# A change to a kernel

A Trainium2 kernel in Tile. Each change is traced through the code before it is run; then its result is given, and at the end why.

## The inputs

From the reference program:

~~~python
D_MODEL = 1024
BATCH = 1
SEQ = 2048
DEPTH = 1
D_INNER = D_MODEL
HEAD_DIM = 64
N_HEADS = D_INNER // HEAD_DIM
N_MIXERS = 2
GRID_W = 64
NA_ROWS = 8
NA_COLS = 16
NA_QBLOCK = 16
NA_KBLOCK = NA_QBLOCK + NA_COLS
DIL_PAIRS = ((128, 1), (512, 4), (2048, 16))
N_DIL_GROUPS = len(DIL_PAIRS)
RMS_EPS = 1e-6
NEG_INF = -1e30
kernel_name = "hybrid_natten_dilated_encoder"
_drawn_inputs = setup_inputs
def setup_inputs(seed: int = 0) -> dict:
    key = jax.random.key(seed)
    ks = jax.random.split(key, 10)
    f32 = jnp.float32
    n_in_a = 4 * D_INNER
    n_in_b = (3 * N_DIL_GROUPS + 1) * D_INNER
    return {
        "x": jax.random.normal(ks[0], (BATCH, SEQ, D_MODEL), f32),
        "norm_0": 1.0 + 0.02 * jax.random.normal(ks[1], (D_MODEL,), f32),
        "w_in_0": jax.random.normal(ks[2], (D_MODEL, n_in_a), f32) * D_MODEL ** -0.5,
        "rpb_0": 0.02 * jax.random.normal(ks[3], (N_HEADS, 2 * NA_ROWS - 1, 2 * NA_COLS - 1), f32),
        "w_out_0": jax.random.normal(ks[4], (D_INNER, D_MODEL), f32) * D_INNER ** -0.5,
        "norm_1": 1.0 + 0.02 * jax.random.normal(ks[5], (D_MODEL,), f32),
        "w_in_1": jax.random.normal(ks[6], (D_MODEL, n_in_b), f32) * D_MODEL ** -0.5,
        "w_out_1": jax.random.normal(ks[7], (D_INNER, D_MODEL), f32) * D_INNER ** -0.5,
        "norm_f": 1.0 + 0.02 * jax.random.normal(ks[8], (D_MODEL,), f32),
    }
def setup_inputs(seed=0):
    import zlib
    import numpy as np
    out = dict(_drawn_inputs(seed))
    spreads = {}
    factors = {'norm_0': 8.0, 'rpb_0': 24.106, 'norm_f': 8.985}
    for name, (base, spread) in spreads.items():
        noise = np.random.default_rng([zlib.crc32(name.encode()), seed]).standard_normal(out[name].shape)
        drawn = base * np.exp(spread * noise) if base else spread * noise
        out[name] = __import__('jax').numpy.asarray(drawn.astype(out[name].dtype))
    for name, factor in factors.items():
        out[name] = (out[name] * factor).astype(out[name].dtype)
    return out
~~~

## The kernel

This version passes the check below.

~~~python
from contextlib import ExitStack
import numpy as np
import concourse.bass as bass
import concourse.tile as tile
from concourse import mybir
from concourse._compat import with_exitstack
from concourse.masks import make_identity
F32 = mybir.dt.float32
F32R = mybir.dt.float32r
BF16 = mybir.dt.bfloat16
I32 = mybir.dt.int32
AF = mybir.ActivationFunctionType
OP = mybir.AluOpType
PSUM = bass.MemoryType.PSUM
DRAM = bass.MemoryType.DRAM
S, D, H, HD = 2048, 1024, 16, 64
ROWS, GW, KH, KW = 32, 64, 8, 16
NK = D // 128
NU = 4 * D // 256
NP = H // 2
RPB_ROWS, RPB_W = 26, 32
EPS = 1e-6
NEG = -1e30
KEY_ROWS = [(0, 11), (4, 19), (12, 27), (20, 32)]
KEY_COLS = [(0, 24), (8, 40), (24, 56), (40, 64)]
ROW_TYPE = [0, 1, 1, 2]
COL_TYPE = [0, 1, 1, 2]
TYPE_ROWS = [(0, 11), (-4, 11), (-4, 8)]
TYPE_COLS = [(0, 24), (-8, 24), (-8, 16)]
MASK_N = [[(u1 - u0) * (v1 - v0) for v0, v1 in TYPE_COLS] for u0, u1 in TYPE_ROWS]
MASK_ALL = sum(sum(n) for n in MASK_N)
KINDS = {"q": 0, "k": 4, "v": 8, "g": 12}
def mask_table():
    out = []
    for t, (u0, u1) in enumerate(TYPE_ROWS):
        T = (0, 1, 3)[t]
        for c, (v0, v1) in enumerate(TYPE_COLS):
            C = (0, 1, 3)[c]
            qr = T * 8 + np.arange(8)[:, None, None, None]
            qc = C * 16 + np.arange(16)[None, :, None, None]
            kr = T * 8 + np.arange(u0, u1)[None, None, :, None]
            kc = C * 16 + np.arange(v0, v1)[None, None, None, :]
            rs = np.clip(qr - KH // 2, 0, ROWS - KH)
            cs = np.clip(qc - KW // 2, 0, GW - KW)
            ok = (kr >= rs) & (kr < rs + KH) & (kc >= cs) & (kc < cs + KW)
            out.append(np.where(ok, 0.0, NEG).astype(np.float32).reshape(128, -1))
    return np.concatenate(out, axis=1)
def blocks(T):
    r0, r1 = KEY_ROWS[T]
    out = []
    for g in range(r0 // 4, (r1 + 3) // 4):
        halves = [h for h in range(2) if abs(2 * T + h - g) <= 1]
        out.append((g, 4 * g - r0, min(4, r1 - 4 * g), halves[0] * 64, len(halves) * 64))
    return out
@with_exitstack
def build(ctx, tc, x, xt, wg, rpb, w_out, n0, nf, masks, out):
    nc = tc.nc
    ctx.enter_context(tc.manual_schedule())
    dram = ctx.enter_context(tc.tile_pool(name="dram", bufs=1, space=DRAM))
    q_hi = [dram.tile([128, S], F32, name=f"q_hi{p}") for p in range(NP)]
    q_lo = [dram.tile([128, S], F32, name=f"q_lo{p}") for p in range(NP)]
    k_hi = [dram.tile([128, S], F32, name=f"k_hi{p}") for p in range(NP)]
    k_lo = [dram.tile([128, S], F32, name=f"k_lo{p}") for p in range(NP)]
    sgd = [dram.tile([128, S], F32, name=f"sgd{p}") for p in range(NP)]
    vd = [dram.tile([2, 4, GW, 8, 128], F32, name=f"vd{u}") for u in range(4)]
    ogd = [dram.tile([128, NP, 512], F32, name=f"ogd{T}") for T in range(4)]
    def pool(name, bufs):
        p = ctx.enter_context(tc.tile_pool(name=name, bufs=bufs))
        return lambda shape, dt, nm: p.tile(shape, dt, name=nm, tag=name)
    one = ctx.enter_context(tc.tile_pool(name="one", bufs=1))
    xs = pool("xs", 32)
    wp = pool("wp", 8)
    raw = pool("raw", 6)
    kp = pool("kp", 4)
    qp = pool("qp", 4)
    vp = pool("vp", 6)
    sp = pool("sp", 2)
    xp = pool("xp", 4)
    pa = pool("pa", 2)
    mp = pool("mp", 8)
    ep = pool("ep", 4)
    ev = pool("ev", 8)
    rbp = pool("rbp", 4)
    dgp = pool("dgp", 1)
    tiny = ctx.enter_context(tc.tile_pool(name="tiny", bufs=6))
    banks = ctx.enter_context(tc.tile_pool(name="banks", bufs=8, space=PSUM))
    def bank(n, name):
        return banks.tile([128, n], F32, name=name, tag="bank")
    ident = one.tile([128, 128], F32, name="ident")
    make_identity(nc, ident)
    ones = one.tile([128, 128], F32, name="ones")
    nc.vector.memset(ones, 1.0)
    mk = one.tile([128, MASK_ALL], BF16, name="mk")
    rt = one.tile([128, 16], F32, name="rt")
    g0 = one.tile([128, NK], F32, name="g0")
    acc = one.tile([128, 512], F32, name="acc")
    nc.sync.dma_start(g0, n0)
    def rsqrt(y, m, n):
        h = tiny.tile([128, 8], I32, name="h")[:, :n]
        a = tiny.tile([128, 8], F32, name="a")[:, :n]
        nc.vector.tensor_scalar(h, m.bitcast(I32), 1, None, op0=OP.arith_shift_right)
        nc.vector.tensor_scalar(y.bitcast(I32), h, -1, 0x5F3759DF, op0=OP.mult, op1=OP.add)
        for _ in range(3):
            nc.vector.tensor_tensor(a, y, y, OP.mult)
            nc.vector.scalar_tensor_tensor(a, a, -0.5, m, op0=OP.mult, op1=OP.mult)
            nc.vector.scalar_tensor_tensor(y, a, 1.5, y, op0=OP.add, op1=OP.mult)
    def load_masks():
        nc.sync.dma_start(mk, masks)
    hh, hl = {}, {}
    rb = {}
    raws, wh, wl = {}, {}, {}
    woh, wol = {}, {}
    def load_item(it):
        kind, a, b = it
        if kind in "tr":
            return
        t = raw([128, 512], F32, "raw")
        raws[it] = t
        if kind in "xs":
            nc.sync.dma_start(t, xt[a * 128:(a + 1) * 128, b * 512:(b + 1) * 512])
        elif kind == "w":
            u = a[0]
            nc.sync.dma_start(t.rearrange("p (k c) -> p k c", c=256), wg[u, :, 2 * b:2 * b + 2, :])
        else:
            nc.sync.dma_start(t, w_out[a * 128:(a + 1) * 128, b * 512:(b + 1) * 512])
    def square(k, t, c):
        if k == 0:
            nc.scalar.activation(acc, t, AF.Square)
        else:
            sq = ev([128, 512], F32, "sq")
            nc.scalar.activation(sq, t, AF.Square)
            (nc.vector if k % 2 or c == 0 else nc.gpsimd).tensor_tensor(acc, acc, sq, OP.add)
    def use_item(it):
        kind, a, b = it
        if kind == "t":
            return stats(b)
        if kind == "r":
            return spread_rstd(b)
        t = raws.pop(it)
        if kind == "x":
            h, l = xs([128, 512], F32R, "hh"), xs([128, 512], F32R, "hl")
            hh[a, b], hl[a, b] = h, l
            nc.scalar.activation(h, t, AF.Copy, scale=g0[:, a:a + 1])
            nc.vector.scalar_tensor_tensor(l, t, g0[:, a:a + 1], h.bitcast(F32), op0=OP.mult, op1=OP.subtract)
            if b < 2:
                square(a, t, b)
        elif kind == "s":
            square(a, t, b)
        elif kind == "w":
            if b % 2 == 0:
                wh[a, b // 2] = wp([128, 4, 256], F32R, "wh")
                wl[a, b // 2] = wp([128, 4, 256], F32R, "wl")
            t = t.rearrange("p (k c) -> p k c", c=256)
            s = slice(b % 2 * 2, b % 2 * 2 + 2)
            h, l = wh[a, b // 2], wl[a, b // 2]
            nc.scalar.activation(h[:, s], t, AF.Copy)
            (nc.gpsimd if b % 2 and state["half"] > 0 else nc.vector).tensor_tensor(l[:, s], t, h[:, s].bitcast(F32), OP.subtract)
        else:
            h, l = xs([128, 512], F32R, "woh"), xs([128, 512], F32R, "wol")
            woh[a, b], wol[a, b] = h, l
            nc.scalar.activation(h, t, AF.Copy)
            (nc.gpsimd if b else nc.vector).tensor_tensor(l, t, h.bitcast(F32), OP.subtract)
    dgs = {}
    def stats(c):
        p = bank(16, "prt")
        for i in range(4):
            nc.tensor.matmul(p[:, i:i + 1], acc[:, i * 128:(i + 1) * 128], ones[:, :1], start=True, stop=True)
        m = tiny.tile([128, 8], F32, name="m")[:, :4]
        nc.vector.tensor_scalar(m, p[:, :4], 1.0 / D, EPS, op0=OP.mult, op1=OP.add)
        rsqrt(rt[:, 4 * c:4 * c + 4], m, 4)
        dg = dgs[c] = dgp([128, 512], F32, "dg")
        for i in range(4):
            nc.vector.tensor_scalar(dg[:, i * 128:(i + 1) * 128], ident, rt[:, 4 * c + i:4 * c + i + 1], None,
                                    op0=OP.mult)
    def spread_rstd(c):
        p = bank(512, "prb")
        nc.tensor.matmul(p, ones, dgs.pop(c), start=True, stop=True)
        rb[c] = rbp([128, 512], F32, "rb")
        nc.scalar.activation(rb[c], p, AF.Copy)
    halves = []
    for ph in range(2):
        cs = (2 * ph, 2 * ph + 1)
        for j in range(4):
            first, last = j == 0, j == 3
            us = [(k, j) for k in "kqvg"]
            groups = [us[:2], us[2:3], us[3:]] if first else ([us[:1], us[1:2], us[2:]] if last else [[u] for u in us])
            for g in groups:
                for c in cs:
                    halves += [(k, j, ph, c) for k, j in g]
    last_use = {}
    for n, (k, j, ph, c) in enumerate(halves):
        last_use["w", (KINDS[k] + j, ph)] = n
        last_use["x", c] = n
    end = len(halves)
    extra = {("q", 1, 1): [("s", b, 2) for b in range(NK)],
             ("v", 1, 1): [("t", 0, 2)],
             ("g", 1, 1): [("r", 0, 2)],
             ("k", 2, 1): [("s", b, 3) for b in range(NK)],
             ("q", 2, 1): [("t", 0, 3)],
             ("v", 2, 1): [("r", 0, 3)]}
    items, seen = [], set()
    for n, (k, j, ph, c) in enumerate(halves):
        a = (KINDS[k] + j, ph)
        wi = [("w", a, b) for b in range(4)] if a not in seen else []
        xi = [("x", b, c) for b in range(NK)] if c not in seen else []
        seen |= {a, c}
        if n == 0:
            for b in range(4):
                items += [wi[b], xi[2 * b], xi[2 * b + 1]]
        else:
            items += [("t", 0, 0)] if c == 1 and xi else []
            items += xi + wi if ph else wi + xi
            if n == 4:
                items += [("t", 0, 1)]
        if ph == 0 and (k, j, c) in extra:
            items += extra[k, j, c]
    items += [("o", a, b) for b in range(2) for a in range(NK)]
    AHEAD = 5
    state = dict(used=0, loaded=0, half=-1, done_halves=0)
    def may_use(it):
        kind, a, b = it
        d = state["done_halves"]
        if kind == "w":
            live = {i[1] for i in items[:state["used"]] if i[0] == "w" and last_use["w", i[1]] >= d}
            return a in live or len(live) < 2
        if kind == "x":
            return sum(last_use["x", i] >= d for i in {i[2] for i in items[:state["used"]] if i[0] == "x"} - {b}) < 2
        if kind == "o":
            return last_use["x", 2 + b] < d
        return True
    def load_ahead():
        while state["loaded"] < min(len(items), state["used"] + AHEAD):
            load_item(items[state["loaded"]])
            state["loaded"] += 1
    def consume(n):
        for _ in range(n):
            load_ahead()
            if state["used"] == len(items) or not may_use(items[state["used"]]):
                return
            it = items[state["used"]]
            state["used"] += 1
            use_item(it)
    def need(it):
        while it in items[state["used"]:]:
            before = state["used"]
            consume(1)
            assert state["used"] > before, (it, items[state["used"]])
    def tiled(t):
        return t.rearrange("p (r C c) -> p C r c", r=8, c=16)
    def blocked(t):
        return t.rearrange("p (C r c) -> p C r c", r=8, c=16)
    pending = []
    clock = [0.0]
    later = []
    def store(key, lag, f):
        n = len(later)
        while n and later[n - 1][0] > clock[0] + lag:
            n -= 1
        later.insert(n, (clock[0] + lag, key, f))
    def due(n):
        clock[0] += n
        while later and later[0][0] <= clock[0]:
            later.pop(0)[2]()
    written = set()
    def must(*keys):
        assert all(k in written for k in keys), keys
        for n in range(len(later) - 1, -1, -1):
            if later[n][1] in keys:
                for _ in range(n + 1):
                    later.pop(0)[2]()
                break
    def flush(c):
        if c not in rb:
            spread_rstd(c)
        while pending:
            pending.pop(0)()
    def evac(kind, hp, c, p):
        while sum(e[1][0] in "kqg" for e in later) > 1:
            later.pop(0)[2]()
        s = slice(c * 512, c * 512 + 512)
        tmp = ev([128, 512], F32, "tmp")
        if kind == "k":
            nc.vector.tensor_tensor(tmp, p, rb[c], OP.mult)
        else:
            nc.vector.tensor_tensor(blocked(tmp), tiled(p), tiled(rb[c]), OP.mult)
        if kind == "g":
            sg = ev([128, 512], F32, "sg")
            nc.scalar.activation(sg, tmp, AF.Tanh, scale=0.5)
            nc.vector.scalar_tensor_tensor(sg, sg, 1.0, tmp, op0=OP.add, op1=OP.mult)
            written.add(("g", hp, c))
            store(("g", hp, c), 12, lambda: nc.sync.dma_start(sgd[hp][:, s], sg))
            return
        hi = ev([128, 512], F32R, "hi")
        lo = ev([128, 512], F32R, "lo")
        if kind == "q":
            nc.scalar.activation(hi, tmp, AF.Copy, scale=HD ** -0.5)
            nc.vector.scalar_tensor_tensor(lo, tmp, HD ** -0.5, hi.bitcast(F32), op0=OP.mult, op1=OP.subtract)
        else:
            nc.scalar.activation(hi, tmp, AF.Copy)
            nc.gpsimd.tensor_tensor(lo, tmp, hi.bitcast(F32), OP.subtract)
        dh, dl = (q_hi, q_lo) if kind == "q" else (k_hi, k_lo)
        written.add((kind, hp, c))
        store((kind, hp, c), 12, lambda: (nc.sync.dma_start(dh[hp][:, s], hi.bitcast(F32)),
                                          nc.sync.dma_start(dl[hp][:, s], lo.bitcast(F32))))
    def group(w, a, c):
        p = bank(512, "pp")
        cols = slice(a * 128, a * 128 + 128)
        for k in range(NK):
            if k in (3, 6):
                consume(1)
            nc.tensor.matmul(p, wh[w, k // 4][:, k % 4, cols], hh[k, c], start=(k == 0), stop=False)
            yield 1
            nc.tensor.matmul(p, wh[w, k // 4][:, k % 4, cols], hl[k, c], start=False, stop=False)
            yield 1
            nc.tensor.matmul(p, wl[w, k // 4][:, k % 4, cols], hh[k, c], start=False, stop=(k == NK - 1))
            yield 1
        return p
    def group_v(w, t):
        c, o = divmod(t, 4)
        o = slice(o * 128, o * 128 + 128)
        p = bank(256, "pv")
        for k in range(NK):
            h, l = wh[w, k // 4][:, k % 4], wl[w, k // 4][:, k % 4]
            nc.tensor.matmul(p, hh[k, c][:, o], h, start=(k == 0), stop=False)
            yield 0.53
            nc.tensor.matmul(p, hh[k, c][:, o], l, start=False, stop=False)
            yield 0.53
            nc.tensor.matmul(p, hl[k, c][:, o], h, start=False, stop=(k == NK - 1))
            yield 0.53
        v = ev([128, 256], F32, "v")
        nc.scalar.activation(v, p, AF.Copy, scale=rt[:, t:t + 1])
        dst = vd[w[0] - 8].rearrange("h r c g d -> g (r c) h d")[t // 2, t % 2 * 128:t % 2 * 128 + 128]
        written.add(("v", w[0] - 8, t))
        store(("v", w[0] - 8, t), 8, lambda: nc.sync.dma_start(dst, v.rearrange("p (h d) -> p h d", h=2)))
    def first_groups(w):
        ps = [bank(512, "pp") for _ in range(2)]
        for k in range(NK):
            need(("x", k, 0))
            need(("w", w, k // 2))
            for a, p in enumerate(ps):
                cols = slice(a * 128, a * 128 + 128)
                h, l = wh[w, k // 4][:, k % 4, cols], wl[w, k // 4][:, k % 4, cols]
                nc.tensor.matmul(p, h, hh[k, 0], start=(k == 0), stop=False)
                nc.tensor.matmul(p, h, hl[k, 0], start=False, stop=False)
                nc.tensor.matmul(p, l, hh[k, 0], start=False, stop=(k == NK - 1))
        return ps
    def projections():
        for n, (kind, j, ph, c) in enumerate(halves):
            state["half"] = n
            w = (KINDS[kind] + j, ph)
            if n == 0:
                for a, p in enumerate(first_groups(w)):
                    pending.append(lambda a=a, p=p: evac("k", a, 0, p))
                yield 1
            elif kind == "v":
                for i in range(4):
                    consume(2)
                    for b in range(4):
                        need(("w", w, b))
                    yield from group_v(w, 4 * c + i)
            else:
                for a in range(2):
                    if n == len(halves) - 1:
                        load_og(0) if a == 0 else split_og(0)
                    consume(2 if n < 4 else 1)
                    for b in range(4):
                        need(("w", w, b))
                    for k in range(NK):
                        need(("x", k, c))
                    p = yield from group(w, a, c)
                    pending.append(lambda kind=kind, hp=2 * j + a, c=c, p=p: evac(kind, hp, c, p))
                    if n == 1 and not a:
                        need(("t", 0, 0))
                    if n == 3 and not a:
                        need(("t", 0, 1))
                    if n > 3 or n and a and n != 2:
                        flush(c)
            state["done_halves"] = n + 1
    KT, VT, QT, EM, SG, E = {}, {}, {}, {}, {}, {}
    OG = {}
    order = [(p, 0) for p in range(NP)]
    order += [(p, T) for p in range(6) for T in (1, 2, 3)]
    order += [(p, T) for T in (1, 2, 3) for p in (6, 7)]
    pairs = [(p, T, (h, h + 1)) for p, T in order for h in (0, 2)]
    N = len(pairs)
    def width(C):
        return KEY_COLS[C][1] - KEY_COLS[C][0]
    def load_qk(p, T):
        r0, r1 = KEY_ROWS[T]
        n = (r1 - r0) * GW
        must(*[("k", p, c) for c in range(r0 // 8, (r1 + 7) // 8)], ("q", p, T))
        KT[p, T] = []
        for src in (k_hi, k_lo):
            t = kp([128, 960], F32R, "kt")
            KT[p, T].append(t.rearrange("p (r c) -> p r c", c=GW))
            nc.sync.dma_start(t[:, :n].bitcast(F32), src[p][:, r0 * GW:r1 * GW])
        QT[p, T] = []
        for src in (q_hi, q_lo):
            t = qp([128, 512], F32R, "qt")
            QT[p, T].append(t)
            nc.sync.dma_start(t.bitcast(F32), src[p][:, T * 512:T * 512 + 512])
    def load_v(p, T, C):
        r0, r1 = KEY_ROWS[T]
        g0_, g1_ = r0 // 4, (r1 + 3) // 4
        c0, c1 = KEY_COLS[C]
        must(*[("v", p // 2, t) for t in range(r0 // 2, 2 * g1_)])
        t = vp([128, 4, 128], F32, "vt")
        VT[p, T, C] = t
        src = vd[p // 2][p % 2].rearrange("r c g d -> r c (g d)")
        nc.sync.dma_start(t[:4 * (c1 - c0), :g1_ - g0_].rearrange("p g d -> p (g d)"),
                          src[:, c0:c1, g0_ * 128:g1_ * 128])
    def load_sg(p, T):
        must(("g", p, T))
        SG[p, T] = sp([128, 512], F32, "sgt")
        nc.sync.dma_start(SG[p, T], sgd[p][:, T * 512:T * 512 + 512])
    def load_e(p):
        for s in range(2):
            t = ep([128, 480], F32, "e")
            E[p, s] = t.rearrange("p (u v) -> p u v", v=32)
            nc.sync.dma_start(t, rpb[2 * p + s])
    def bias(p, ty, cty):
        m0 = sum(sum(n) for n in MASK_N[:ty]) + sum(MASK_N[ty][:cty])
        (u0, u1), (v0, v1) = TYPE_ROWS[ty], TYPE_COLS[cty]
        n = MASK_N[ty][cty]
        sh = lambda a: a.rearrange("p (u v) -> p u v", v=v1 - v0)
        for s in range(2):
            t = mp([128, 480], F32, "em")[:, :n]
            EM[p, ty, cty, s] = t
            (nc.vector if s else nc.gpsimd).tensor_tensor(
                sh(t), E[p, s][:, u0 + 4:u1 + 4, v0 + 8:v1 + 8], sh(mk[:, m0:m0 + n]), OP.add)
    X, PT, O, ST = {}, {}, {}, {}
    def scores(i):
        p, T, cs = pairs[i]
        kh, kl = KT[p, T]
        qh, ql = QT[p, T]
        r0, r1 = KEY_ROWS[T]
        got = []
        for C in cs:
            c0, c1 = KEY_COLS[C]
            qs = slice(C * 128, C * 128 + 128)
            pst = [bank((r1 - r0) * (c1 - c0), f"s{s}") for s in range(2)]
            for m, (qq, kk) in enumerate(((qh, kh), (qh, kl), (ql, kh))):
                for s in range(2):
                    a = slice(s * 64, s * 64 + 64)
                    nc.tensor.matmul(pst[s], qq[a, qs], kk[a, :r1 - r0, c0:c1], start=(m == 0), stop=(m == 2))
            got.append((C, pst))
        for C, pst in got:
            n = (r1 - r0) * width(C)
            ST[i, C] = st = tiny.tile([128, 6], F32, name="st")
            X[i, C] = [xp([128, 480], F32, f"x{s}")[:, :n] for s in range(2)]
            for s in range(2):
                nc.vector.tensor_tensor_reduce(X[i, C][s], pst[s], EM[p, ROW_TYPE[T], COL_TYPE[C], s], -1.0, 1e38,
                                               OP.add, OP.min, st[:, s:s + 1])
            for s in range(2):
                nc.scalar.activation(X[i, C][s], X[i, C][s], AF.Exp, bias=st[:, s:s + 1], scale=-1.0,
                                     accum_out=st[:, 2 + s:3 + s])
    def normalise(i):
        for C in pairs[i][2]:
            st = ST.pop((i, C))
            nc.vector.reciprocal(st[:, 4:6], st[:, 2:4])
            for s in range(2):
                nc.gpsimd.tensor_scalar(X[i, C][s], X[i, C][s], st[:, 4 + s:5 + s], 0.5, op0=OP.mult, op1=OP.mult)
    def turn(dst, i, C, s, blk, q0, nq):
        g, lr, nr = blk[:3]
        w = width(C)
        nc.tensor.transpose(dst[:nr * w], X[i, C][s][q0:q0 + nq, lr * w:(lr + nr) * w],
                            ident[q0:q0 + nq, q0:q0 + nq])
    def split(T):
        bl = blocks(T)
        return [b for b in bl if b[4] == 128], [b for b in bl if b[4] == 64]
    def turns(i):
        p, T, cs = pairs[i]
        full, part = split(T)
        halves_ = [full + [b for b in part if b[3] == 64 * h] for h in range(2)]
        for C in cs:
            t = PT[i, C] = pa([128, 768], F32, "pta")
            slots = t.rearrange("p (n h q) -> p h n q", h=2, q=64)
            ph = [bank(384, f"ph{h}") for h in range(2)]
            for j in range(3):
                for s in range(2):
                    for h in range(2):
                        if j < len(halves_[h]):
                            o = j * 128 + s * 64
                            turn(ph[h][:, o:o + 64], i, C, s, halves_[h][j], 64 * h, 64)
            for h in range(2):
                four = sum(b[2] == 4 for b in halves_[h])
                k = 4 * width(C)
                put = (lambda o, i_: nc.scalar.activation(o, i_, AF.Copy)) if h else nc.vector.tensor_copy
                put(slots[:k, h, :2 * four], ph[h][:k, :128 * four].rearrange("p (n q) -> p n q", q=64))
                if four < len(halves_[h]):
                    k = halves_[h][four][2] * width(C)
                    put(slots[:k, h, 2 * four:2 * four + 2],
                        ph[h][:k, 128 * four:128 * four + 128].rearrange("p (n q) -> p n q", q=64))
    def values(i):
        p, T, cs = pairs[i]
        full, part = split(T)
        if cs[0] == 0:
            O[p, T] = bank(512, "o")
        o = O[p, T]
        g0_ = KEY_ROWS[T][0] // 4
        vt = {C: VT.pop((p, T, C)) for C in cs}
        for C in cs:
            X.pop((i, C))
        def product(C, s, blk, t, at, first, last):
            g, lr, nr, q0, nq = blk
            k = nr * width(C)
            nc.tensor.matmul(o[s * 64:s * 64 + 64, C * 128 + q0:C * 128 + q0 + nq],
                             vt[C][:k, g - g0_, s * 64:s * 64 + 64], t[:k, at:at + nq],
                             start=first, stop=last, skip_group_check=True)
        for C in cs:
            for b, blk in enumerate(full):
                for s in range(2):
                    product(C, s, blk, PT[i, C], b * 256 + s * 128, b == 0, False)
            for h, blk in enumerate(part):
                for s in range(2):
                    product(C, s, blk, PT[i, C], 512 + s * 128 + blk[3], False, h == len(part) - 1)
            del PT[i, C]
        if cs[1] == 3:
            og = ev([128, 512], F32, "og")
            nc.vector.tensor_tensor(og, o, SG.pop((p, T)), OP.mult)
            written.add(("og", p, T))
            store(("og", p, T), 8, lambda: nc.sync.dma_start(ogd[T][:, p], og))
    late = {}
    def late_loads():
        nfb = [ev([128, 512], F32, "nfb") for _ in range(2)]
        for j in range(2):
            nc.sync.dma_start(nfb[j], bass.AP(tensor=nf.tensor, offset=nf.offset + 512 * j,
                                              ap=[[0, 128], [1, 512]]))
        late["nf"] = nfb
    RES, G = {}, {}
    tiles = S // 128
    def og_ready(n):
        return n < tiles and all(("og", p, n // 4) in written for p in range(NP))
    def load_og(n):
        T, i = divmod(n, 4)
        must(*[("og", p, T) for p in range(NP)])
        G[n] = t = wp([128, NK, 128], F32, "ograw")
        nc.sync.dma_start(t, ogd[T][:, :, i * 128:i * 128 + 128])
    def load_res(n):
        RES[n] = [raw([128, 512], F32, "xr") for _ in range(2)]
        for j in range(2):
            nc.sync.dma_start(RES[n][j], x[n * 128:n * 128 + 128, 512 * j:512 * j + 512])
    def split_og(n):
        t = G[n]
        h, l = wp([128, NK, 128], F32R, "gh"), wp([128, NK, 128], F32R, "gl")
        for j in range(2):
            s = slice(4 * j, 4 * j + 4)
            nc.scalar.activation(h[:, s], t[:, s], AF.Copy)
            nc.vector.tensor_tensor(l[:, s], t[:, s], h[:, s].bitcast(F32), OP.subtract)
        G[n] = (h, l)
    def finish(n, ps):
        xr = RES.pop(n)
        y = [ev([128, 512], F32, "y") for _ in range(2)]
        st = tiny.tile([128, 8], F32, name="st3")
        for j in range(2):
            nc.vector.tensor_tensor(y[j], ps[j], xr[j], OP.add)
            nc.scalar.activation(xr[j], y[j], AF.Square, accum_out=st[:, j:j + 1])
        def root():
            nc.vector.tensor_tensor(st[:, 2:3], st[:, 0:1], st[:, 1:2], OP.add)
            nc.vector.tensor_scalar(st[:, 3:4], st[:, 2:3], 1.0 / D, EPS, op0=OP.mult, op1=OP.add)
            rsqrt(st[:, 4:5], st[:, 3:4], 1)
        def scale():
            nc.vector.scalar_tensor_tensor(y[0], y[0], st[:, 4:5], late["nf"][0], op0=OP.mult, op1=OP.mult)
            nc.scalar.activation(y[1], y[1], AF.Copy, scale=st[:, 4:5])
            nc.gpsimd.tensor_tensor(y[1], y[1], late["nf"][1], OP.mult)
        def send():
            for j in range(2):
                nc.sync.dma_start(out[n * 128:n * 128 + 128, 512 * j:512 * j + 512], y[j])
        store(("y", n), 8, root)
        store(("y", n), 12, scale)
        store(("y", n), 26, send)
    def outputs():
        ready = dict(loaded=1, split=1)
        def ahead(n):
            while ready["loaded"] <= min(n + 2, tiles - 1) and og_ready(ready["loaded"]):
                load_og(ready["loaded"])
                load_res(ready["loaded"])
                ready["loaded"] += 1
        for n in range(tiles):
            while n >= ready["loaded"]:
                ahead(n)
                if n >= ready["loaded"]:
                    yield None
            while n >= ready["split"]:
                split_og(ready["split"])
                ready["split"] += 1
            ahead(n)
            gh, gl = G.pop(n)
            ps = []
            for j in range(2):
                p = bank(512, "po")
                ps.append(p)
                for k in range(NK):
                    while (k, j) not in woh:
                        consume(1)
                    if n < 2 and k % 2 == 0:
                        consume(1)
                    nc.tensor.matmul(p, gh[:, k], woh[k, j], start=(k == 0), stop=False)
                    yield 1
                    nc.tensor.matmul(p, gl[:, k], woh[k, j], start=False, stop=False)
                    yield 1
                    nc.tensor.matmul(p, gh[:, k], wol[k, j], start=False, stop=(k == NK - 1))
                    yield 1
                if j == 0 and ready["split"] == n + 1 and n + 1 < ready["loaded"]:
                    split_og(n + 1)
                    ready["split"] += 1
                    if n == 0:
                        load_res(0)
                        late_loads()
            finish(n, ps)
    z = ev([128, 512], BF16, "z")
    nc.gpsimd.memset(z, 0.0)
    zp = bank(512, "zp")
    for _ in range(10):
        nc.tensor.matmul(zp, z[:, :128], z, start=True, stop=True)
    weight = {k: 96 if k != "v" else 24 * 8 * 0.53 for k in "kqvg"}
    quad = sum(weight.values())
    amount = [quad / 4] * 16 + [quad / 12] * 36 + [34.0] * 6 + [46.0] * (N + 1 - 58)
    fill = projections()
    outs = outputs()
    credit = [0.0]
    alive = [True]
    def feed(n):
        credit[0] += n
        while credit[0] > 0:
            if alive[0]:
                got = next(fill, None)
                if got is None:
                    alive[0] = False
                    continue
            else:
                got = next(outs, None)
                if got is None:
                    due(credit[0])
                    credit[0] = 0.0
                    return
            credit[0] -= got
            due(got)
    feed(1)
    load_masks()
    while state["half"] < 8:
        feed(12)
    def prepare(i):
        p, T, cs = pairs[i]
        m = i // 2
        nx = order[m + 1] if m + 1 < len(order) else None
        ty = ROW_TYPE[T]
        if cs[0] == 0:
            for key in [key for key in EM if key[:2] != (p, ty)]:
                del EM[key]
            bias(p, ty, 2) if (p, ty, 2, 0) not in EM else None
            for C in cs:
                load_v(p, T, C)
            if nx:
                load_qk(*nx)
                if nx[0] != p:
                    load_e(nx[0])
        else:
            for C in cs:
                load_v(p, T, C)
            load_sg(p, T)
            if nx and (nx[0], ROW_TYPE[nx[1]]) != (p, ty):
                for s in range(2):
                    del EM[p, ty, 0, s]
                for cty in (0, 1):
                    bias(nx[0], ROW_TYPE[nx[1]], cty)
    load_e(0)
    load_qk(0, 0)
    for cty in (0, 1):
        bias(0, 0, cty)
    for i in range(N + 1):
        a = amount[i]
        feed(a * 0.45)
        if i:
            normalise(i - 1)
        if i < N:
            prepare(i)
        feed(a * 0.55)
        if i:
            turns(i - 1)
        if i < N:
            scores(i)
        if i:
            values(i - 1)
    while next(outs, 0) != 0:
        due(1)
    due(1e9)
def kernel(**inputs):
    import concourse.bacc as _bacc
    import ml_dtypes
    from concourse.bass_utils import run_bass_kernel_spmd as _run
    x = np.asarray(inputs["x"]).reshape(S, D)
    xp = x.reshape(4, 8, 4, 16, D).transpose(0, 2, 1, 3, 4).reshape(S, D)
    pad = np.zeros((H, RPB_ROWS, RPB_W), np.asarray(inputs["rpb_0"]).dtype)
    pad[:, 6:6 + 2 * KH - 1, :2 * KW - 1] = np.asarray(inputs["rpb_0"])
    pad = pad.reshape(H, -1)
    spread = np.stack([pad[:, (9 - r) * RPB_W + 7 - c:][:, :480] for r in range(8) for c in range(16)], axis=1)
    arrays = {
        "x": np.ascontiguousarray(xp),
        "xt": np.ascontiguousarray(x.T),
        "wg": np.ascontiguousarray(np.asarray(inputs["w_in_0"]).reshape(NK, 128, NU, 256).transpose(2, 1, 0, 3)),
        "rpb": np.ascontiguousarray(spread),
        "w_out": np.ascontiguousarray(np.asarray(inputs["w_out_0"])),
        "n0": np.ascontiguousarray(np.asarray(inputs["norm_0"]).reshape(NK, 128).T),
        "nf": np.ascontiguousarray(np.asarray(inputs["norm_f"])),
        "masks": mask_table().astype(ml_dtypes.bfloat16),
    }
    nc = _bacc.Bacc("TRN2", target_bir_lowering=False, num_devices=1, dynamic_dma_scratch_size=2048)
    args = [nc.dram_tensor(f"in_{n}_dram", a.shape, mybir.dt.from_np(a.dtype), kind="ExternalInput").ap()
            for n, a in arrays.items()]
    args.append(nc.dram_tensor("out_0_dram", (S, D), F32, kind="ExternalOutput").ap())
    with tile.TileContext(nc) as tc:
        build(tc, *args)
    r = _run(nc, [{f"in_{n}_dram": a for n, a in arrays.items()}], core_ids=[0])
    y = r.results[0]["out_0_dram"].reshape(4, 4, 8, 16, D).transpose(0, 2, 1, 3, 4)
    return np.ascontiguousarray(y).reshape(1, S, D)
~~~

## The check

Each version is built for the chip and then run in the instruction-level simulator with its race detector on. The run must end, and the outputs must be finite and agree with the reference within bounds. A version can fail by a data race, a semaphore race, a deadlock, NaN or inf, wrong values, a read of memory that it has not written, or a refusal by the build. The simulator fills memory that was never written with NaN and refuses most reads of bytes that still belong to an earlier tile. Tile gives a tile its slot at its first write; tiles of one tag take their slots in the order in which the code first writes them, while other ready work may be reordered; a deadlock over slots is found when the kernel is built.

## Change 1, to the kernel above

~~~diff
--- before.py
+++ after.py
@@ -21,6 +21,7 @@
 RPB_ROWS, RPB_W = 26, 32
 EPS = 1e-6
 NEG = -1e30
+XS = 38
 KEY_ROWS = [(0, 11), (4, 19), (12, 27), (20, 32)]
 KEY_COLS = [(0, 24), (8, 40), (24, 56), (40, 64)]
 ROW_TYPE = [0, 1, 1, 2]
@@ -53,7 +54,7 @@
         out.append((g, 4 * g - r0, min(4, r1 - 4 * g), halves[0] * 64, len(halves) * 64))
     return out
 @with_exitstack
-def build(ctx, tc, x, xt, wg, rpb, w_out, n0, nf, masks, out):
+def build(ctx, tc, x, xt, xn, wg, rpb, w_out, n0, nf, masks, out):
     nc = tc.nc
     ctx.enter_context(tc.manual_schedule())
     dram = ctx.enter_context(tc.tile_pool(name="dram", bufs=1, space=DRAM))
@@ -68,9 +69,9 @@
         p = ctx.enter_context(tc.tile_pool(name=name, bufs=bufs))
         return lambda shape, dt, nm: p.tile(shape, dt, name=nm, tag=name)
     one = ctx.enter_context(tc.tile_pool(name="one", bufs=1))
-    xs = pool("xs", 32)
+    xs = pool("xs", XS)
     wp = pool("wp", 8)
-    raw = pool("raw", 6)
+    xrp = pool("xrp", 4)
     kp = pool("kp", 4)
     qp = pool("qp", 4)
     vp = pool("vp", 6)
@@ -80,8 +81,7 @@
     mp = pool("mp", 8)
     ep = pool("ep", 4)
     ev = pool("ev", 8)
-    rbp = pool("rbp", 4)
-    dgp = pool("dgp", 1)
+    rbp = pool("rbp", 3)
     tiny = ctx.enter_context(tc.tile_pool(name="tiny", bufs=6))
     banks = ctx.enter_context(tc.tile_pool(name="banks", bufs=8, space=PSUM))
     def bank(n, name):
@@ -93,7 +93,7 @@
     mk = one.tile([128, MASK_ALL], BF16, name="mk")
     rt = one.tile([128, 16], F32, name="rt")
     g0 = one.tile([128, NK], F32, name="g0")
-    acc = one.tile([128, 512], F32, name="acc")
+    ss = one.tile([128, 32], F32, name="ss")
     nc.sync.dma_start(g0, n0)
     def rsqrt(y, m, n):
         h = tiny.tile([128, 8], I32, name="h")[:, :n]
@@ -108,28 +108,22 @@
         nc.sync.dma_start(mk, masks)
     hh, hl = {}, {}
     rb = {}
-    raws, wh, wl = {}, {}, {}
+    wh, wl, raws = {}, {}, {}
     woh, wol = {}, {}
     def load_item(it):
         kind, a, b = it
         if kind in "tr":
             return
-        t = raw([128, 512], F32, "raw")
-        raws[it] = t
-        if kind in "xs":
+        t = raws[it] = (xrp if kind == "s" else xs)([128, 512], F32, "raw")
+        if kind == "s":
+            nc.sync.dma_start(t, xn[(4 * b + a // 2) * 128:(4 * b + a // 2) * 128 + 128,
+                                    a % 2 * 512:a % 2 * 512 + 512])
+        elif kind == "x":
             nc.sync.dma_start(t, xt[a * 128:(a + 1) * 128, b * 512:(b + 1) * 512])
         elif kind == "w":
-            u = a[0]
-            nc.sync.dma_start(t.rearrange("p (k c) -> p k c", c=256), wg[u, :, 2 * b:2 * b + 2, :])
+            nc.sync.dma_start(t.rearrange("p (k c) -> p k c", c=256), wg[a[0], :, 2 * b:2 * b + 2, :])
         else:
             nc.sync.dma_start(t, w_out[a * 128:(a + 1) * 128, b * 512:(b + 1) * 512])
-    def square(k, t, c):
-        if k == 0:
-            nc.scalar.activation(acc, t, AF.Square)
-        else:
-            sq = ev([128, 512], F32, "sq")
-            nc.scalar.activation(sq, t, AF.Square)
-            (nc.vector if k % 2 or c == 0 else nc.gpsimd).tensor_tensor(acc, acc, sq, OP.add)
     def use_item(it):
         kind, a, b = it
         if kind == "t":
@@ -137,15 +131,13 @@
         if kind == "r":
             return spread_rstd(b)
         t = raws.pop(it)
-        if kind == "x":
+        if kind == "s":
+            nc.scalar.activation(t, t, AF.Square, accum_out=ss[:, 8 * b + a:8 * b + a + 1])
+        elif kind == "x":
             h, l = xs([128, 512], F32R, "hh"), xs([128, 512], F32R, "hl")
             hh[a, b], hl[a, b] = h, l
             nc.scalar.activation(h, t, AF.Copy, scale=g0[:, a:a + 1])
             nc.vector.scalar_tensor_tensor(l, t, g0[:, a:a + 1], h.bitcast(F32), op0=OP.mult, op1=OP.subtract)
-            if b < 2:
-                square(a, t, b)
-        elif kind == "s":
-            square(a, t, b)
         elif kind == "w":
             if b % 2 == 0:
                 wh[a, b // 2] = wp([128, 4, 256], F32R, "wh")
@@ -154,7 +146,8 @@
             s = slice(b % 2 * 2, b % 2 * 2 + 2)
             h, l = wh[a, b // 2], wl[a, b // 2]
             nc.scalar.activation(h[:, s], t, AF.Copy)
-            (nc.gpsimd if b % 2 and state["half"] > 0 else nc.vector).tensor_tensor(l[:, s], t, h[:, s].bitcast(F32), OP.subtract)
+            (nc.gpsimd if b % 2 and state["half"] > 1 else nc.vector).tensor_tensor(
+                l[:, s], t, h[:, s].bitcast(F32), OP.subtract)
         else:
             h, l = xs([128, 512], F32R, "woh"), xs([128, 512], F32R, "wol")
             woh[a, b], wol[a, b] = h, l
@@ -162,13 +155,12 @@
             (nc.gpsimd if b else nc.vector).tensor_tensor(l, t, h.bitcast(F32), OP.subtract)
     dgs = {}
     def stats(c):
-        p = bank(16, "prt")
-        for i in range(4):
-            nc.tensor.matmul(p[:, i:i + 1], acc[:, i * 128:(i + 1) * 128], ones[:, :1], start=True, stop=True)
         m = tiny.tile([128, 8], F32, name="m")[:, :4]
-        nc.vector.tensor_scalar(m, p[:, :4], 1.0 / D, EPS, op0=OP.mult, op1=OP.add)
+        pair = ss[:, 8 * c:8 * c + 8].rearrange("p (t j) -> p t j", j=2)
+        nc.vector.tensor_tensor(m, pair[:, :, 0], pair[:, :, 1], OP.add)
+        nc.vector.tensor_scalar(m, m, 1.0 / D, EPS, op0=OP.mult, op1=OP.add)
         rsqrt(rt[:, 4 * c:4 * c + 4], m, 4)
-        dg = dgs[c] = dgp([128, 512], F32, "dg")
+        dg = dgs[c] = ev([128, 512], F32, "dg")
         for i in range(4):
             nc.vector.tensor_scalar(dg[:, i * 128:(i + 1) * 128], ident, rt[:, 4 * c + i:4 * c + i + 1], None,
                                     op0=OP.mult)
@@ -192,12 +184,14 @@
         last_use["w", (KINDS[k] + j, ph)] = n
         last_use["x", c] = n
     end = len(halves)
-    extra = {("q", 1, 1): [("s", b, 2) for b in range(NK)],
-             ("v", 1, 1): [("t", 0, 2)],
-             ("g", 1, 1): [("r", 0, 2)],
-             ("k", 2, 1): [("s", b, 3) for b in range(NK)],
-             ("q", 2, 1): [("t", 0, 3)],
-             ("v", 2, 1): [("r", 0, 3)]}
+    sums = lambda c: [("s", b, c) for b in range(NK)]
+    extra = {2: sums(0) + [("t", 0, 0)],
+             4: sums(1) + [("t", 0, 1)],
+             8: sums(2) + [("t", 0, 2)],
+             9: [("r", 0, 2)],
+             12: sums(3),
+             14: [("t", 0, 3)],
+             16: [("r", 0, 3)]}
     items, seen = [], set()
     for n, (k, j, ph, c) in enumerate(halves):
         a = (KINDS[k] + j, ph)
@@ -205,37 +199,41 @@
         xi = [("x", b, c) for b in range(NK)] if c not in seen else []
         seen |= {a, c}
         if n == 0:
+            wq = (KINDS["q"], 0)
+            seen |= {wq}
             for b in range(4):
-                items += [wi[b], xi[2 * b], xi[2 * b + 1]]
+                items += [wi[b], xi[2 * b], xi[2 * b + 1], ("w", wq, b)]
         else:
-            items += [("t", 0, 0)] if c == 1 and xi else []
             items += xi + wi if ph else wi + xi
-            if n == 4:
-                items += [("t", 0, 1)]
-        if ph == 0 and (k, j, c) in extra:
-            items += extra[k, j, c]
+        items += extra.get(n, [])
     items += [("o", a, b) for b in range(2) for a in range(NK)]
-    AHEAD = 5
     state = dict(used=0, loaded=0, half=-1, done_halves=0)
+    def live_x():
+        return [i for i in items[:state["loaded"]] if i[0] == "x" and last_use["x", i[2]] >= state["done_halves"]]
+    def may_load(it):
+        kind, a, b = it
+        if kind in "tr":
+            return True
+        if kind == "s":
+            return sum(i[0] == "s" for i in raws) < 4
+        kept = 2 * (len(live_x()) + sum(i[0] == "o" for i in items[:state["loaded"]]))
+        return kept + (2 if kind in "xo" else 0) + sum(i[0] != "s" for i in raws) < XS
     def may_use(it):
         kind, a, b = it
         d = state["done_halves"]
         if kind == "w":
             live = {i[1] for i in items[:state["used"]] if i[0] == "w" and last_use["w", i[1]] >= d}
             return a in live or len(live) < 2
-        if kind == "x":
-            return sum(last_use["x", i] >= d for i in {i[2] for i in items[:state["used"]] if i[0] == "x"} - {b}) < 2
-        if kind == "o":
-            return last_use["x", 2 + b] < d
         return True
     def load_ahead():
-        while state["loaded"] < min(len(items), state["used"] + AHEAD):
+        reach = 30 if state["half"] < 1 else 10
+        while state["loaded"] < min(len(items), state["used"] + reach) and may_load(items[state["loaded"]]):
             load_item(items[state["loaded"]])
             state["loaded"] += 1
     def consume(n):
         for _ in range(n):
             load_ahead()
-            if state["used"] == len(items) or not may_use(items[state["used"]]):
+            if state["used"] >= state["loaded"] or not may_use(items[state["used"]]):
                 return
             it = items[state["used"]]
             state["used"] += 1
@@ -272,8 +270,8 @@
     def flush(c):
         if c not in rb:
             spread_rstd(c)
-        while pending:
-            pending.pop(0)()
+        while pending and pending[0][0] == c:
+            pending.pop(0)[1]()
     def evac(kind, hp, c, p):
         while sum(e[1][0] in "kqg" for e in later) > 1:
             later.pop(0)[2]()
@@ -332,13 +330,14 @@
         dst = vd[w[0] - 8].rearrange("h r c g d -> g (r c) h d")[t // 2, t % 2 * 128:t % 2 * 128 + 128]
         written.add(("v", w[0] - 8, t))
         store(("v", w[0] - 8, t), 8, lambda: nc.sync.dma_start(dst, v.rearrange("p (h d) -> p h d", h=2)))
-    def first_groups(w):
-        ps = [bank(512, "pp") for _ in range(2)]
+    def first_groups():
+        ws = [(KINDS[k], 0) for k in "kq"]
+        ps = [bank(512, "pp") for _ in range(4)]
         for k in range(NK):
-            need(("x", k, 0))
-            need(("w", w, k // 2))
-            for a, p in enumerate(ps):
-                cols = slice(a * 128, a * 128 + 128)
+            for n, p in enumerate(ps):
+                w, cols = ws[n // 2], slice(n % 2 * 128, n % 2 * 128 + 128)
+                need(("x", k, 0))
+                need(("w", w, k // 2))
                 h, l = wh[w, k // 4][:, k % 4, cols], wl[w, k // 4][:, k % 4, cols]
                 nc.tensor.matmul(p, h, hh[k, 0], start=(k == 0), stop=False)
                 nc.tensor.matmul(p, h, hl[k, 0], start=False, stop=False)
@@ -349,31 +348,40 @@
             state["half"] = n
             w = (KINDS[kind] + j, ph)
             if n == 0:
-                for a, p in enumerate(first_groups(w)):
-                    pending.append(lambda a=a, p=p: evac("k", a, 0, p))
+                for a, p in enumerate(first_groups()):
+                    pending.append((0, lambda a=a, p=p: evac("kq"[a // 2], a % 2, 0, p)))
                 yield 1
+            elif n == 1:
+                pass
             elif kind == "v":
                 for i in range(4):
                     consume(2)
                     for b in range(4):
                         need(("w", w, b))
                     yield from group_v(w, 4 * c + i)
+                    if n == 4 and i == 1:
+                        need(("t", 0, 1))
+                        flush(1)
             else:
                 for a in range(2):
                     if n == len(halves) - 1:
-                        load_og(0) if a == 0 else split_og(0)
+                        if a == 0:
+                            load_og(0)
+                        else:
+                            split_og(0)
+                            load_res(0)
+                            load_nf()
                     consume(2 if n < 4 else 1)
                     for b in range(4):
                         need(("w", w, b))
                     for k in range(NK):
                         need(("x", k, c))
                     p = yield from group(w, a, c)
-                    pending.append(lambda kind=kind, hp=2 * j + a, c=c, p=p: evac(kind, hp, c, p))
-                    if n == 1 and not a:
+                    pending.append((c, lambda kind=kind, hp=2 * j + a, c=c, p=p: evac(kind, hp, c, p)))
+                    if n == 3 and not a:
                         need(("t", 0, 0))
-                    if n == 3 and not a:
-                        need(("t", 0, 1))
-                    if n > 3 or n and a and n != 2:
+                        flush(0)
+                    if n > 3:
                         flush(c)
             state["done_halves"] = n + 1
     KT, VT, QT, EM, SG, E = {}, {}, {}, {}, {}, {}
@@ -519,15 +527,14 @@
             og = ev([128, 512], F32, "og")
             nc.vector.tensor_tensor(og, o, SG.pop((p, T)), OP.mult)
             written.add(("og", p, T))
-            store(("og", p, T), 8, lambda: nc.sync.dma_start(ogd[T][:, p], og))
-    late = {}
-    def late_loads():
-        nfb = [ev([128, 512], F32, "nfb") for _ in range(2)]
+            store(("og", p, T), 3, lambda: nc.sync.dma_start(ogd[T][:, p], og))
+    RES, G = {}, {}
+    nfb = []
+    def load_nf():
         for j in range(2):
-            nc.sync.dma_start(nfb[j], bass.AP(tensor=nf.tensor, offset=nf.offset + 512 * j,
-                                              ap=[[0, 128], [1, 512]]))
-        late["nf"] = nfb
-    RES, G = {}, {}
+            t = rbp([128, 512], F32, "nfb")
+            nfb.append(t)
+            nc.sync.dma_start(t, bass.AP(tensor=nf.tensor, offset=nf.offset + 512 * j, ap=[[0, 128], [1, 512]]))
     tiles = S // 128
     def og_ready(n):
         return n < tiles and all(("og", p, n // 4) in written for p in range(NP))
@@ -537,7 +544,7 @@
         G[n] = t = wp([128, NK, 128], F32, "ograw")
         nc.sync.dma_start(t, ogd[T][:, :, i * 128:i * 128 + 128])
     def load_res(n):
-        RES[n] = [raw([128, 512], F32, "xr") for _ in range(2)]
+        RES[n] = [xrp([128, 512], F32, "xr") for _ in range(2)]
         for j in range(2):
             nc.sync.dma_start(RES[n][j], x[n * 128:n * 128 + 128, 512 * j:512 * j + 512])
     def split_og(n):
@@ -560,23 +567,25 @@
             nc.vector.tensor_scalar(st[:, 3:4], st[:, 2:3], 1.0 / D, EPS, op0=OP.mult, op1=OP.add)
             rsqrt(st[:, 4:5], st[:, 3:4], 1)
         def scale():
-            nc.vector.scalar_tensor_tensor(y[0], y[0], st[:, 4:5], late["nf"][0], op0=OP.mult, op1=OP.mult)
+            nc.vector.scalar_tensor_tensor(y[0], y[0], st[:, 4:5], nfb[0], op0=OP.mult, op1=OP.mult)
             nc.scalar.activation(y[1], y[1], AF.Copy, scale=st[:, 4:5])
-            nc.gpsimd.tensor_tensor(y[1], y[1], late["nf"][1], OP.mult)
+            nc.gpsimd.tensor_tensor(y[1], y[1], nfb[1], OP.mult)
         def send():
             for j in range(2):
                 nc.sync.dma_start(out[n * 128:n * 128 + 128, 512 * j:512 * j + 512], y[j])
         store(("y", n), 8, root)
         store(("y", n), 12, scale)
         store(("y", n), 26, send)
+    ready = dict(loaded=1, split=1, now=0)
+    def ahead(n):
+        while ready["loaded"] <= min(n + 2, tiles - 1) and og_ready(ready["loaded"]):
+            load_og(ready["loaded"])
+            if ready["loaded"] == n + 1:
+                load_res(n + 1)
+            ready["loaded"] += 1
     def outputs():
-        ready = dict(loaded=1, split=1)
-        def ahead(n):
-            while ready["loaded"] <= min(n + 2, tiles - 1) and og_ready(ready["loaded"]):
-                load_og(ready["loaded"])
-                load_res(ready["loaded"])
-                ready["loaded"] += 1
         for n in range(tiles):
+            ready["now"] = n
             while n >= ready["loaded"]:
                 ahead(n)
                 if n >= ready["loaded"]:
@@ -584,6 +593,8 @@
             while n >= ready["split"]:
                 split_og(ready["split"])
                 ready["split"] += 1
+            if n not in RES:
+                load_res(n)
             ahead(n)
             gh, gl = G.pop(n)
             ps = []
@@ -604,9 +615,6 @@
                 if j == 0 and ready["split"] == n + 1 and n + 1 < ready["loaded"]:
                     split_og(n + 1)
                     ready["split"] += 1
-                    if n == 0:
-                        load_res(0)
-                        late_loads()
             finish(n, ps)
     z = ev([128, 512], BF16, "z")
     nc.gpsimd.memset(z, 0.0)
@@ -615,7 +623,7 @@
         nc.tensor.matmul(zp, z[:, :128], z, start=True, stop=True)
     weight = {k: 96 if k != "v" else 24 * 8 * 0.53 for k in "kqvg"}
     quad = sum(weight.values())
-    amount = [quad / 4] * 16 + [quad / 12] * 36 + [34.0] * 6 + [46.0] * (N + 1 - 58)
+    amount = [quad / 4] * 16 + [quad / 12] * 36 + [31.0] * 5 + [47.0] * (N + 1 - 57)
     fill = projections()
     outs = outputs()
     credit = [0.0]
@@ -637,6 +645,8 @@
             credit[0] -= got
             due(got)
     feed(1)
+    while state["half"] < 5:
+        feed(12)
     load_masks()
     while state["half"] < 8:
         feed(12)
@@ -682,6 +692,8 @@
             scores(i)
         if i:
             values(i - 1)
+        if not alive[0]:
+            ahead(ready["now"])
     while next(outs, 0) != 0:
         due(1)
     due(1e9)
@@ -698,6 +710,7 @@
     arrays = {
         "x": np.ascontiguousarray(xp),
         "xt": np.ascontiguousarray(x.T),
+        "xn": np.ascontiguousarray(x),
         "wg": np.ascontiguousarray(np.asarray(inputs["w_in_0"]).reshape(NK, 128, NU, 256).transpose(2, 1, 0, 3)),
         "rpb": np.ascontiguousarray(spread),
         "w_out": np.ascontiguousarray(np.asarray(inputs["w_out_0"])),
~~~

### Trace

Step 1. Hunks in order.
- `XS = 38`, a new operand `xn`, and `ss` [128,32] in place of `acc`.
- Pools: `xs` 32→38, `raw` 6 → `xrp` 4, `rbp` 4→3, `dgp` removed with `dg` moved to `ev`.
- `load_item`: raw tiles for x, w and o come from `xs`; s tiles come from `xrp`. `square` is gone; s items use `accum_out` into `ss`.
- `stats` adds pairs of `ss` columns, with no matmul.
- `extra` is keyed by half number; q's first weights move into half 0.
- `live_x` and `may_load` replace parts of `may_use`; the reach is 30 or 10.
- `flush` filters on c; `first_groups` opens four banks; half 1 is empty.
- `load_nf` takes `rbp` tiles; `load_res` takes `xrp`; `ahead` is hoisted and also called from the main loop; the `og` lag is 3; amounts and mask loading move.

Step 2. Halves by hand. Phase 0, j=0: 0 k/c0, 1 q/c0, 2 k/c1, 3 q/c1, 4 v/c0, 5 v/c1, 6 g/c0, 7 g/c1. j=1 is 8 to 15 and j=2 is 16 to 23 (16 k/c0, 17 k/c1, 18 q/c0). j=3: 24 k/c0, 25 k/c1, 26 q/c0, 27 q/c1, 28 v/c0, 29 g/c0, 30 v/c1, 31 g/c1. Phase 1 starts at 32 with c2 and ends at 63 with g/c3.

Step 3. Do the sums mean the same? `xn` rows `(4 * b + a // 2) * 128` with column half `a % 2` land in `ss[:, 8 * b + a...]`. `pair[:, :, 0]` plus `pair[:, :, 1]` is the sum over 1024 features of token t*128+p. `rt[:, 4 * c + t]` has that layout, as `group_v` expects. `xn` sits third in `arrays`, matching the signature. All 8 columns of a chunk precede its t item. Values agree.

Step 4. Can `xs` overfill? At half 0 the 16 items reserve 2*8 for hh/hl plus 16 raws, 32 in all. The ninth x sees 16+2+16=34<38, the tenth 18+2+17=37<38, the eleventh 20+2+18=40, refused. The peak is exactly 38, hh/hl included. In the middle, c0 and c1 keep 32, so six w raws fit. If c2 loads early, two x fit (32+2, then 34+2 once the raw is consumed) and the third waits. At half 32 done is 32 and the old x are dead, so `need` advances. At the end, 16 o items keep 32. `may_load` closes this.

Step 5. PSUM banks: zp, four pp, two at half 2 and one at half 3 make eight. `prb` in `flush(0)` takes zp's bank, whose matmuls are done. Then four evacs free the c=0 banks, since `pending[0][0] == c` stops at the c=1 entries. The latter leave at half 4 after i=1, when `need(("t", 0, 1))` has run. Weights: `may_use` keeps two live sets of four in the eight `wp` slots.

Step 6. `ev` with `dg` added: evac begins with at most one k/q/g store (2 tiles) and adds tmp, hi, lo; one v, one og and one dg give 8 at most. That fits the eight slots.

Step 7. `xrp`: at most four s raws by `sum(i[0] == "s" for i in raws) < 4`. Later, RES n and n+1 hold four; `finish` pops n before the next allocation, and `if n not in RES` prevents a second load. `ahead` from the main loop uses `ready["now"]` and loads at most n+2. With gh/gl of n, a split of n+1 and one ograw, `wp` stays at six or fewer.

Step 8. Space is near the limit, so it is added in bytes per partition. xs 77824, wp 32768, xrp 8192, kp 15360, qp 8192, vp 12288, sp 4096, xp 7680, pa 6144, mp 15360, ep 7680, ev 16384, rbp 6144, tiny about 960, and one about 7328 (mk 6080): about 226400. Active SBUF is 229376 by the Trainium skill's SBUF page; less the kernel's 2048 of scratch leaves 227328. It fits by about 0.9 KiB.

Step 9. Does `rbp` survive with three slots? `rb[c] = rbp([128, 512], F32, "rb")` runs once for each c. rb0 is written in `flush(0)` at half 3, rb1 in `flush(1)` at half 4, and rb2 by the item `9: [("r", 0, 2)]`. That fills all three. The next is `16: [("r", 0, 3)]`, which sits in `items` before the weights of half 18. `need(("w", w, b))` at half 18 therefore consumes it at the latest there, and `consume(1)` may reach it sooner.

Step 10. Is any of the three dead by then? `evac` reads `rb[c]` for every k, q and g. rb0 is read at half 18 and again at 20..., 22, 24, 26 and 29. rb1 is read up to half 31. rb2 is first read at half 32. So four tiles are live and the pool has three slots. The first possible release is rb0's, after the evac of half 29, which the code writes after rb3's first write.

Step 11. Does that wait close a cycle? The write is `nc.scalar.activation(rb[c], p, AF.Copy)` on ScalarE, a FIFO queue, under `tc.manual_schedule()`. Behind it on ScalarE stand `nc.scalar.activation(h[:, s], t, AF.Copy)` for half 18's weights and those of later halves. Matmuls of halves 18 to 29 need those weights, and rb0's last reader needs the matmul of half 29. Thus rb3 waits for rb0's release, which waits for work queued behind rb3. Only a scheduler that moves some ten halves of ScalarE work ahead of the rb3 copy would escape; the data alone would permit that, since rb3 is first read at half 34. How far `manual_schedule` allows it is not printed.

Step 12. The remaining place: nfb takes two more `rbp` slots at half 63, when rb0 to rb2 are finished (rb2's last read is at half 61). That alone would be harmless.

Step 13. Weighing. Values, banks, `xs`, `ev`, `wp` and space close. The one fault met is the fourth `rbp` tile at half 18 at the latest against three slots still to be read. The forecast is a slot deadlock reported while building, with a residual chance that reordering of ready work resolves it.

Verdict before the run: it deadlocks (chance of passing: 24 in 100).

### Result

The version deadlocked.

~~~text
DeadlockException: Deadlock detected!
Tile rb_2071 (needed by I-2072, InstActivation from kernel.py::171) is waiting for a slot of tag 'rbp' of pool 'rbp' (bufs=3); all of that tag's slots are held by rb_1175, rb_558, rb_731.
If the tiles on a line above must be live at the same time, raise bufs= for their tag or give some of them another tag.
  line 725, in kernel: with tile.TileContext(nc) as tc:
~~~

## Trying a fix

Steps 9 to 11 found it: rb_2071 is the copy for c=3, and rb_558, rb_731 and rb_1175 fill `bufs=3`. A repair can write rb3 after rb0's last reader. Step 8 leaves no 2048 bytes, so the items move behind half 33's weights.

~~~diff
--- before.py
+++ after.py
@@ -191,6 +191,5 @@
              9: [("r", 0, 2)],
              12: sums(3),
-             14: [("t", 0, 3)],
-             16: [("r", 0, 3)]}
+             33: [("t", 0, 3), ("r", 0, 3)]}
     items, seen = [], set()
     for n, (k, j, ph, c) in enumerate(halves):
~~~

Half 33's weights pass `may_use` only once half 31's set is dead, so rb3 is written in half 32 or later, after the evacs of halves 29 and 31. It precedes its readers: half 34 needs items behind it, and `group_v` first reads `rt` for c=3 at half 37. Space is unchanged, and `dg` still holds one `ev` slot. At half 63 rb3 and two nfb tiles fill three slots. A later fault that the deadlock hid remains the main risk. Chance of passing: 83 in 100.

The patched version passed the check.

The pass confirms that three `rbp` slots suffice once the copy for c=3 is issued after rb0's last reader; the patched version was not run on a chip. The patch cures the fault and leaves all pool sizes as the change set them. It gives up the early `t` and `r` items for c=3; the `s` items of c=3 stay where the change put them. Moving the `t` item was not tested apart from moving the `r` item.

## Why change 1 failed

The rule comes from the code and the message: when the work that frees a slot is issued behind the write that waits for it, and is not moved ahead of it, the tag needs a slot for every tile still to be read. In the first kernel `rbp = pool("rbp", 4)` gave each chunk its own slot, so an early `("r", 0, 3)` was harmless.

On a chip. The build stops while the instructions are being ordered, so no program exists and nothing reaches a chip.

The trace in hindsight. Steps 9 to 11 decided it.

Step 10 is false in "read at half 18 and again at 20": half 20 is v/c0, and `group_v` scales by `rt`, not `rb`. From half 18 on, the c0 reads are at halves 18, 22, 24, 26 and 29.

Step 4's "once the raw is consumed" is not a condition for the second x: with no other raw waiting, it loads at 34+2+1=37<38 while the first is unconsumed. Its count of two x still holds.

Step 11 left open how far `manual_schedule` reorders; the result settles that no reordering rescued the build. The patched version keeps the same pools and passed, so the space that step 8 adds up did fit.

To carry over. When a change cuts a pool's slots, list each tile's first write and last read in issue order, including items consumed early through look-ahead. Then check that the work behind the waiting write is not what frees the slot.
